# A change to a kernel

A Trainium2 kernel in raw Bass. Each change is traced through the code before it is run; then its result is given, and at the end why.

## The inputs

From the reference program:

~~~python
D_MODEL = 1024
BATCH = 1
SEQ = 256
DEPTH = 1
DEC_BATCH = 1
DEC_SEQ = 32
PAST_LEN = 256
CHUNK = 64
EPS = 1e-6
D_POOL = D_MODEL // 2
POOL_WINDOWS = (2, 4, 8, 16)
POOL_GROUPS = len(POOL_WINDOWS)
POOL_GW = D_POOL // POOL_GROUPS
POOL_OUT_GW = D_MODEL // POOL_GROUPS
POOL_PAD = max(POOL_WINDOWS) - 1
D_CONV = D_MODEL // 2
CONV_WIDTH = 31
CONV_PAD = CONV_WIDTH - 1
N_EXPERTS = 32
TOP_K = 4
D_FF = D_MODEL
SWIGLU_LIMIT = 7.0
SWIGLU_ALPHA = 1.702
D_IN = D_POOL + 2 * D_CONV
kernel_name = "hybrid_pool_conformer_moe_stream_step"
_drawn_inputs = setup_inputs
def setup_inputs(seed: int = 0) -> dict:
    key = jax.random.key(seed)
    ks = jax.random.split(key, 32)
    f32 = jnp.float32
    def nrm(k, shape, scale):
        return jax.random.normal(k, shape, f32) * scale
    D = D_MODEL
    return {
        "x_prompt": nrm(ks[0], (BATCH, SEQ, D), 1.0),
        "x_sample": nrm(ks[1], (DEC_BATCH, DEC_SEQ, D), 1.0),
        "state_pool": nrm(ks[2], (DEPTH, DEC_BATCH, POOL_PAD, D_POOL), 1.0),
        "state_conv": nrm(ks[3], (DEPTH, DEC_BATCH, CONV_PAD, D_CONV), 1.0),
        "c_prompt": nrm(ks[4], (BATCH, D), 1.0),
        "c_sample": nrm(ks[5], (DEC_BATCH, D), 1.0),
        "norm1_g": 1.0 + nrm(ks[6], (DEPTH, D), 0.02),
        "norm2_g": 1.0 + nrm(ks[7], (DEPTH, D), 0.02),
        "final_g": 1.0 + nrm(ks[8], (D,), 0.02),
        "w_ada": nrm(ks[9], (DEPTH, D, 6 * D), 0.3 * D ** -0.5),
        "b_ada": nrm(ks[10], (DEPTH, 6 * D), 0.02),
        "w_in": nrm(ks[11], (DEPTH, D, D_IN), D ** -0.5),
        "pool_w": nrm(ks[12], (DEPTH, POOL_GROUPS, POOL_GW, POOL_OUT_GW), POOL_GW ** -0.5),
        "pool_scale": 1.0 + nrm(ks[13], (DEPTH, D), 0.02),
        "conv_dw": nrm(ks[14], (DEPTH, CONV_WIDTH, D_CONV), CONV_WIDTH ** -0.5),
        "conv_b": nrm(ks[15], (DEPTH, D_CONV), 0.02),
        "conv_ln_g": 1.0 + nrm(ks[16], (DEPTH, D_CONV), 0.02),
        "conv_ln_b": nrm(ks[17], (DEPTH, D_CONV), 0.02),
        "conv_w_out": nrm(ks[18], (DEPTH, D_CONV, D), D_CONV ** -0.5),
        "gate_w": nrm(ks[19], (DEPTH, D, 2 * D), D ** -0.5),
        "gate_b": nrm(ks[20], (DEPTH, 2 * D), 0.02),
        "w_out": nrm(ks[21], (DEPTH, D, D), D ** -0.5),
        "router_w": nrm(ks[22], (DEPTH, D, N_EXPERTS), D ** -0.5),
        "router_b": nrm(ks[23], (DEPTH, N_EXPERTS), 0.01),
        "exp_w_gate": nrm(ks[24], (DEPTH, N_EXPERTS, D, D_FF), D ** -0.5),
        "exp_b_gate": nrm(ks[25], (DEPTH, N_EXPERTS, D_FF), 0.01),
        "exp_w_up": nrm(ks[26], (DEPTH, N_EXPERTS, D, D_FF), D ** -0.5),
        "exp_b_up": nrm(ks[27], (DEPTH, N_EXPERTS, D_FF), 0.01),
        "exp_w_down": nrm(ks[28], (DEPTH, N_EXPERTS, D_FF, D), D_FF ** -0.5),
        "exp_b_down": nrm(ks[29], (DEPTH, N_EXPERTS, D), 0.01),
    }
def setup_inputs(seed=0):
    import zlib
    import numpy as np
    out = dict(_drawn_inputs(seed))
    spreads = {}
    factors = {'state_pool': 3.946,
     'norm2_g': 4.665,
     'final_g': 8.887,
     'pool_scale': 7.116,
     'conv_b': 8.0,
     'conv_ln_g': 8.0,
     'conv_ln_b': 8.0,
     'gate_b': 8.0,
     'router_b': 4.356,
     'exp_b_gate': 31.609,
     'exp_b_up': 32.96,
     'exp_b_down': 64.0}
    for name, (base, spread) in spreads.items():
        noise = np.random.default_rng([zlib.crc32(name.encode()), seed]).standard_normal(out[name].shape)
        drawn = base * np.exp(spread * noise) if base else spread * noise
        out[name] = __import__('jax').numpy.asarray(drawn.astype(out[name].dtype))
    for name, factor in factors.items():
        out[name] = (out[name] * factor).astype(out[name].dtype)
    return out
~~~

## The kernel

This version passes the check below. Parts that the changes do not touch are left out, as marked.

~~~python
from contextlib import ExitStack
import concourse.bass as bass
from concourse import mybir
F32 = mybir.dt.float32
I32 = mybir.dt.int32
ALU = mybir.AluOpType
ACT = mybir.ActivationFunctionType
AX = mybir.AxisListType.X
P = 128
D = 1024
KD = D // P
NP_TOK, NS_TOK = 256, 32
TOK = NP_TOK + NS_TOK
TT = 3
ROWS = [P, P, NS_TOK]
EPS = 1e-6
WINDOWS = (2, 4, 8, 16)
POOL_PAD = max(WINDOWS) - 1
WIDTH = 31
CONV_PAD = WIDTH - 1
DC = D // 2
CT = DC // P
E = 32
TOPK = 4
LIMIT = 7.0
FAR = 3.4028234e38
ALPHA = 1.702
SLOTS = 64
MAX_ITEMS_E = -(-TOK // SLOTS)
MAX_ITEMS = E + TOPK * TOK // SLOTS
N_TAB = MAX_ITEMS + 2
HALF = 512
PSEG = [(POOL_PAD, 0, NP_TOK), (2 * POOL_PAD + NP_TOK, NP_TOK, NS_TOK)]
CSEG = [(CONV_PAD, 0, NP_TOK), (2 * CONV_PAD + NP_TOK, NP_TOK, NS_TOK)]
PEXT = TOK + 2 * POOL_PAD
CEXT = TOK + 2 * CONV_PAD
CW = CEXT - CONV_PAD
RING = 12
SLOT = 2 * D
PIECES = 12
FRONT = ([("ada", 0, k) for k in range(KD)] + [("in", c, 0) for c in (4, 2, 5, 3, 0, 1)]
         + [piece for c in range(8) for piece in (("gate", c, 0), ("ada", 1 + c // 4, 2 * c % 8), ("ada", 1 + c // 4, 2 * c % 8 + 1))]
         + [("pool", 0, 0)] + [("conv", h, 0) for h in range(2)] + [("out", q, h) for q in range(2) for h in range(2)])
N_FRONT = len(FRONT)
F_END = -(-N_FRONT // RING) * RING
USES = [len([f for f in range(N_FRONT) if f % RING == s]) for s in range(RING)]
CONV_SPLIT = 18
STATES_AT, MEAN_AT, VAR_AT = (1, 2), 5, 7
WO_BANK = (5, 6, 4, 5)
LAST_ORDER = (0, 2, 1)
ACC_BANK = (4, 7, 6, 5, 4, 7)
C_N1, C_GB, C_PS, C_CB, C_LG, C_LB, N_COLS = 0, 8, 24, 32, 36, 40, 44
def build(nc, x_prompt, x_sample, state_pool, state_conv, c_prompt, c_sample, norm1_g, norm2_g, final_g,
          w_ada, b_ada, w_in, pool_w, pool_scale, conv_dw, conv_b, conv_ln_g, conv_ln_b, conv_w_out,
          gate_w, gate_b, w_out, router_w, router_b, exp_w_gate, exp_b_gate, exp_w_up, exp_b_up,
          exp_w_down, exp_b_down, y_prompt, y_sample, new_pool_p, new_conv_p, new_pool_s, new_conv_s):
    with ExitStack() as ctx:
        def sb(name, shape, dt=F32):
            return ctx.enter_context(nc.sbuf_tensor(name, shape, dt))
        def sem(name):
            return ctx.enter_context(nc.semaphore(name))
        ring = sb("ring", [P, RING, SLOT])
        x = sb("x", [P, TT, D])
        h2 = sb("h2", [P, TT, D])
        ident = sb("ident", [P, P])
        before = sb("before", [P, P])
# ... lines 67 to 88 left out
        routed = sb("routed", [P, 2, TT, E + 1])
# ... lines 90 to 98 left out
        def view(start, *shape):
            n = 1
            for s in shape:
                n *= s
            a = arena[:, start:start + n]
            if len(shape) == 2:
                a = a.rearrange("p (a b) -> p a b", b=shape[1])
            return a
        hT = view(0, KD, TOK)
        gates = view(2304, 2 * KD, TOK)
        merged = view(6912, KD, TOK)
# ... lines 110 to 113 left out
        rows = view(12276, 3, HALF)
# ... lines 115 to 121 left out
        g1b = view(0, 2, D)
# ... lines 123 to 125 left out
        acc = view(2304, TT, D)
        xg = view(5376, HALF)
        xgT = view(5888, HALF)
        ohwT = view(6400, TT * P)
# ... lines 130 to 134 left out
        ysb = view(7424, HALF)
        oh = view(7936, TT, SLOTS)
        ohw = view(8320, TT, 2 * SLOTS)
        cmp = view(0, N_TAB, E)
        fgb = view(11640, D)
        wT = view(12664, TOK)
        bd_rows = view(13812, D)[0:E, :]
        bias_table = biases[0:E, :, :]
        ybuf = h2
        h2T = biases[:, :, :].rearrange("p a b -> p (a b)").rearrange("p (k n) -> p k n", k=KD)
        h2T_s = cT
        ln_mean, ln_var = view(6912, CW), view(6912 + CW, CW)
        bank = [ctx.enter_context(nc.psum_tensor(f"bank{i}", [P, HALF], F32)) for i in range(8)]
        slot_ld = [sem(f"slot_ld{s}") for s in range(RING)]
        piece_used = sem("piece_used")
# ... lines 150 to 159 left out
        bd_ld = sem("bd_ld")
# ... lines 161 to 170 left out
        cols_ready = sem("cols_ready")
# ... lines 172 to 178 left out
        xT_ev = sem("xT_ev")
        ada_mm = sem("ada_mm")
        rows_ready = sem("rows_ready")
# ... lines 182 to 209 left out
        cm_ev = sem("cm_ev")
        merged_ready = sem("merged_ready")
        h2_zero = sem("h2_zero")
        spread_ld = [sem("g1_ld"), sem("sh2_a2_ld"), sem("g2_ld")]
        rows_out = [sem("rows_out1"), sem("rows_out2")]
        wo_mm = sem("wo_mm")
        wo_ev = sem("wo_ev")
        x2_ready = sem("x2_ready")
        ssq2 = sem("ssq2")
        sqrt_ready = sem("sqrt_ready")
        mean2 = sem("mean2")
        h2_ready = sem("h2_ready")
        h2T_mm = sem("h2T_mm")
        h2T_ev = [sem("h2T_ev0"), sem("h2T_ev1")]
        hist0_ready = sem("hist0_ready")
        logit_mm = sem("logit_mm")
        shifted = sem("shifted")
        exp_ready = sem("exp_ready")
        sel_ready = sem("sel_ready")
        rank_mm = sem("rank_mm")
        w_ready = sem("w_ready")
        wT_mm = sem("wT_mm")
        wT_ev = sem("wT_ev")
        accb_mm = sem("accb_mm")
        acc_init = sem("acc_init")
        base_ready = sem("base_ready")
        owner_ready = sem("owner_ready")
        work_zero = sem("work_zero")
        oh_ready = sem("oh_ready")
        ohw_ready = sem("ohw_ready")
        xg_mm = sem("xg_mm")
        xg_ev = sem("xg_ev")
        xgT_mm = sem("xgT_mm")
        xgT_ev = sem("xgT_ev")
        ohwT_mm = sem("ohwT_mm")
        ohwT_ev = sem("ohwT_ev")
# ... lines 246 to 256 left out
        y_ev = sem("y_ev")
# ... lines 258 to 268 left out
        mod_rows = nc.dram_tensor("mod_rows", (2, 2, 2 * D), F32, kind="Internal").ap()
# ... lines 270 to 278 left out
        def front_piece(f):
            kind, a, b = FRONT[f]
            slot = ring[:, f % RING, :]
            if kind == "ada":
                return wada_v[b][:, 4 * HALF * a:4 * HALF * (a + 1)], slot
            if kind in ("in", "gate"):
                src = win_v if kind == "in" else gate_v
                return src[:, :, 256 * a:256 * (a + 1)], slot.rearrange("p (k n) -> p k n", k=KD)
            if kind == "pool":
                return poolw_v, slot[:, 0:D].rearrange("p (k n) -> p k n", k=CT)
            if kind == "conv":
                return convw_v[:, :, HALF * a:HALF * (a + 1)], slot.rearrange("p (k n) -> p k n", k=CT)
            return (wout_v[:, 4 * a:4 * a + 4, HALF * b:HALF * (b + 1)], slot.rearrange("p (k n) -> p k n", k=4))
        def front_ready(eng, f):
            eng.wait_ge(slot_ld[f % RING], 16 * (f // RING + 1))
        first_of = {}
# ... lines 295 to 300 left out
                     biases[0:CONV_PAD, 0, DC:D], biases[0:CONV_PAD, 0, 0:DC]]
        def last_bank(t, hh):
            return bank[5][32 * hh:32 * hh + 32, :] if t == 2 else bank[(6, 3)[t] + hh][:, :]
        def turned(eng, t, half):
            eng.wait_ge(h2T_mm, 2 * t + 1 + half)
            if t < 2:
                src = bank[2 * t + half][:, :].rearrange("p (k n) -> p k n", n=P)
                dst = h2T[:, 4 * half:4 * half + 4, P * t:P * (t + 1)]
            else:
                src = bank[(7, 3)[half]][:, 0:4 * NS_TOK].rearrange("p (k n) -> p k n", n=NS_TOK)
                dst = h2T_s[:, 4 * half:4 * half + 4, :]
            if half == 0:
                nc.scalar.activation(dst, src, ACT.Copy).then_inc(h2T_ev[0], 1)
            else:
                nc.vector.tensor_copy(dst, src).then_inc(h2T_ev[1], 1)
        block = ctx.enter_context(nc.Block())
        @block.sync
        def _(sp):
            sp.dma_start(x[:, 0:2, :], x_prompt[0].rearrange("(t p) d -> p t d", p=P)).then_inc(x_ld, 16)
            sp.dma_start(x[0:NS_TOK, 2, :], x_sample[0]).then_inc(x_ld, 16)
            for f in range(N_FRONT):
                if f >= RING:
                    sp.wait_ge(piece_used, f - RING + 1)
                src, dst = front_piece(f)
                sp.dma_start(dst, src).then_inc(slot_ld[f % RING], 16)
            def expert(e, last_use):
                for i in range(PIECES):
                    sp.wait_ge(piece_used, last_use(i))
                    w = (wg_v, wu_v, wd_v)[i // 4]
                    sp.dma_start(ring[:, i, :].rearrange("p (k n) -> p k n", k=2),
                                 w[e][:, 2 * (i % 4):2 * (i % 4) + 2, :]).then_inc(slot_ld[i], 16)
            expert(0, lambda i: max(f for f in range(N_FRONT) if f % RING == i) + 1)
            sp.wait_ge(base_ready, 1)
            with sp.Fori(1, E) as e:
                at = sp.value_load(base_i[0:1, bass.ds(e, 1)], min_val=1, max_val=MAX_ITEMS)
                expert(e, lambda i: at * PIECES + (F_END - PIECES + i + 1))
            sp.dma_start(fgb, final_g.rearrange("(a d) -> a d", a=1).broadcast_to([P, D])).then_inc(fg_ld, 16)
            for i, t in enumerate(LAST_ORDER):
                sp.wait_ge(y_ready, i + 1)
                dst = y_sample[0] if t == 2 else y_prompt[0, P * t:P * (t + 1), :]
                sp.dma_start(dst, ybuf[0:ROWS[t], t, :]).then_inc(stored, 16)
            sp.wait_ge(stored, 16 * (4 + TT))
        @block.gpsimd
        def _(pool):
            g = nc.gpsimd
            n = [0]
            def step(ins):
                n[0] += 1
                ins.then_inc(chain_p, 1)
                pool.wait_ge(chain_p, n[0])
# ... lines 351 to 388 left out
                    if t0 == 0:
                        step(ins)
                ins.then_inc(pooled_ready, 1)
            pool.wait_ge(h2_ready, TT)
            g.memset(ohwT, 0.0).then_inc(work_zero, 1)
            g.memset(ysb, 0.0).then_inc(work_zero, 1)
            pool.wait_ge(base_ready, 1)
            items = pool.value_load(base_i[0:1, E:E + 1], min_val=E, max_val=MAX_ITEMS)
            for i in range(PIECES):
# ... lines 398 to 406 left out
        def _(act):
# ... lines 408 to 493 left out
            def spread(buf, b, at, done):
                for gg, r in ((0, P), (1, NS_TOK)):
                    act.dma_start(buf[0:r, gg, :], mod_rows[b][gg:gg + 1, D * at:D * (at + 1)].broadcast_to([r, D])) \
                        .then_inc(done, 16)
# ... lines 498 to 505 left out
            act.wait_ge(rows_out[1], 64)
            spread(a2b, 1, 0, spread_ld[1])
            spread(g2b, 1, 1, spread_ld[2])
            for t in range(TT):
                r = ROWS[t]
                for hh in range(2):
                    act.wait_ge(x2_ready, 2 * t + hh + 1)
                    a.activation(h2[0:r, t, HALF * hh:HALF * (hh + 1)], x[0:r, t, HALF * hh:HALF * (hh + 1)],
                                 ACT.Square, accum_out=stat[0:r, 12 + 3 * hh + t:13 + 3 * hh + t]).then_inc(ssq2, 1)
                act.wait_ge(mean2, 2 + t)
                a.activation(stat[:, 4 + t:5 + t], stat[:, 8 + t:9 + t], ACT.Sqrt).then_inc(sqrt_ready, 1)
                if t == 0:
                    act.wait_ge(stored, 64)
                turned(act, t, 0)
            act.dma_start(bd_rows, exp_b_down[0]).then_inc(bd_ld, 16)
            act.wait_ge(logit_mm, 1)
            for j, src in enumerate((exp_b_gate, exp_b_up)):
                act.dma_start(bias_table[:, j, :], src[0]).then_inc(bias_ld, 16)
            act.wait_ge(shifted, 1)
            a.activation(rt[:, 5, :, :], rt[:, 4, :, :], ACT.Exp).then_inc(exp_ready, 1)
            act.wait_ge(wT_mm, 1)
            a.activation(wT[0:E, :], bank[6][0:E, 0:TOK], ACT.Copy).then_inc(wT_ev, 1)
            act.wait_ge(xg_mm, 1)
            a.activation(xg, bank[0][:, :], ACT.Copy).then_inc(xg_ev, 1)
            for i in range(2 * TT):
                r = ROWS[i // 2]
                act.wait_ge(accb_mm, i + 1)
                a.activation(acc[0:r, i // 2, HALF * (i % 2):HALF * (i % 2 + 1)], bank[ACC_BANK[i]][0:r, :],
                             ACT.Copy).then_inc(acc_init, 1)
                if i == 1:
                    act.wait_ge(xgT_mm, 1)
                    a.activation(xgT, bank[1][:, :], ACT.Copy).then_inc(xgT_ev, 1)
            for free in (y_ev, ohwT_ev):
                act.sem_inc(free, 1)
            act.wait_ge(base_ready, 1)
            items = act.value_load(base_i[0:1, E:E + 1], min_val=E, max_val=MAX_ITEMS)
            with act.Fori(0, items) as n:
# ... lines 543 to 561 left out
        def _(dve):
            v = nc.vector
            n = [0]
            def step(ins):
                n[0] += 1
                ins.then_inc(chain_v, 1)
                dve.wait_ge(chain_v, n[0])
            def rstd(sums, count):
                ins = v.tensor_scalar(stat[:, 8:11], sums, 1.0 / D, EPS, ALU.mult, ALU.add)
                ins.then_inc(mean2, 1)
                dve.wait_ge(sqrt_ready, count)
                step(v.reciprocal(stat[:, 4:7], stat[:, 4:7]))
# ... lines 574 to 620 left out
            def glu(tiles):
                for c in tiles:
                    m_in = c + 2 if c < 2 else c + 4
                    dve.wait_ge(in_mm, m_in + 1)
                    dve.wait_ge(sig_ready, c + 1)
                    for c0, t0, m in CSEG:
                        ins = v.tensor_tensor(uc_ext[:, c, c0:c0 + m], bank[m_in % 4][:, t0:t0 + m],
                                              sig_g[:, c, t0:t0 + m], ALU.mult)
                    ins.then_inc(u_ready, 1)
# ... lines 630 to 688 left out
            for m in range(KD):
                dve.wait_ge(cm_mm, m + 1)
                v.tensor_tensor(gates[:, KD + m, :], bank[m % 4][:, 0:TOK], gates[:, KD + m, :], ALU.mult).then_inc(cm_ev, 1)
                dve.wait_ge(cm_ev, m + 1)
                v.tensor_tensor(merged[:, m, :], merged[:, m, :], gates[:, KD + m, :], ALU.add).then_inc(merged_ready, 1)
            dve.wait_ge(h2_zero, 1)
            for t in range(TT):
                r, gg = ROWS[t], t // 2
                for hh in range(2):
                    i = 2 * t + hh
                    cs = slice(HALF * hh, HALF * (hh + 1))
                    part = view(13812 + HALF * hh, HALF)[0:r, :]
                    src = bank[6][32 * hh:32 * hh + 32, :] if t == 2 else bank[WO_BANK[i]][:, :]
                    if i == 0:
                        dve.wait_ge(spread_ld[0], 32)
                    dve.wait_ge(wo_mm, i + 1)
                    v.tensor_tensor(part, src, g1b[0:r, gg, cs], ALU.mult).then_inc(wo_ev, 1)
                    dve.wait_ge(wo_ev, i + 1)
                    v.tensor_tensor(x[0:r, t, cs], x[0:r, t, cs], part, ALU.add).then_inc(x2_ready, 1)
                dve.wait_ge(ssq2, 2 * t + 2)
                step(v.tensor_tensor(stat[:, t:t + 1], stat[:, 12 + t:13 + t], stat[:, 15 + t:16 + t], ALU.add))
                v.tensor_scalar(stat[:, 8 + t:9 + t], stat[:, t:t + 1], 1.0 / D, EPS, ALU.mult, ALU.add).then_inc(mean2, 1)
                dve.wait_ge(sqrt_ready, 2 + t)
                step(v.reciprocal(stat[:, 4 + t:5 + t], stat[:, 4 + t:5 + t]))
                if t == 0:
                    dve.wait_ge(spread_ld[1], 64)
                step(v.scalar_tensor_tensor(out=h2[0:r, t, :], in0=x[0:r, t, :], scalar=stat[0:r, 4 + t:5 + t],
                                            in1=a2b[0:r, gg, :], op0=ALU.mult, op1=ALU.mult))
                v.tensor_tensor(h2[0:r, t, :], h2[0:r, t, :], sh2b[0:r, gg, :], ALU.add).then_inc(h2_ready, 1)
                if t == 0:
                    step(v.memset(logit[:, :, :], 0.0))
                    dve.wait_ge(stored, 64)
                turned(dve, t, 1)
            def wide(ap):
                return ap.broadcast_to([P, TT, E])
            dve.wait_ge(logit_mm, 1)
            v.tensor_copy(logit[:, 0:2, :], bank[4][:, 0:2 * E].rearrange("p (t e) -> p t e", e=E))
            step(v.tensor_copy(logit[0:NS_TOK, 2, :], bank[4][0:NS_TOK, 2 * E:3 * E]))
# ... lines 727 to 739 left out
            step(v.reciprocal(stat[:, 27:30], stat[:, 24:27]))
            for t in range(TT):
                ins = v.tensor_scalar(routed[:, 1, t, 0:E], rt[:, 5, t, :], stat[:, 27 + t:28 + t], None, ALU.mult)
            ins.then_inc(w_ready, 1)
            dve.wait_ge(w_ready, 1)
            v.memset(routed[:, 1, :, E:E + 1], 0.0)
            v.memset(routed[:, 0, :, E:E + 1], -1.0)
# ... lines 747 to 755 left out
            def one_hot():
                for t in range(TT):
                    ins = v.tensor_scalar(oh[:, t, :], slot_no[:, 0, :], item_col[:, 0, t:t + 1], None, ALU.is_equal)
                ins.then_inc(oh_ready, 1)
# ... lines 760 to 788 left out
            def add_back(tiles, count):
                dve.wait_ge(scat_mm, count)
                for t in tiles:
                    r = ROWS[t]
                    for hh in range(2):
                        cs = slice(HALF * hh, HALF * (hh + 1))
                        src = bank[5][32 * hh:32 * hh + 32, :] if t == 2 else bank[6 + hh][:, :]
                        ins = v.tensor_tensor(acc[0:r, t, cs], acc[0:r, t, cs], src, ALU.add)
                ins.then_inc(scat_add, 1)
            with dve.Fori(0, items) as n_e:
                nxt = dve.value_load(owner_i[0:1, bass.ds(n_e + 1, 1)], min_val=0, max_val=E)
                dve.wait_ge(ohwT_mm, n_e + 1)
                for t in range(TT):
                    ins = v.tensor_scalar(ohw[:, t, :], both, item_col[:, 0, t:t + 1], item_col[:, 1, t:t + 1],
# ... lines 803 to 837 left out
            def last_results(i, t):
                r = ROWS[t]
                dve.wait_ge(last_mm, i + 1)
                for hh in range(2):
                    cs = slice(HALF * hh, HALF * (hh + 1))
                    v.tensor_tensor(acc[0:r, t, cs], last_bank(t, hh), g2b[0:r, t // 2, cs], ALU.mult).then_inc(last_mul, 1)
                for hh in range(2):
                    cs = slice(HALF * hh, HALF * (hh + 1))
                    dve.wait_ge(last_mul, 2 * i + hh + 1)
                    v.tensor_tensor(x[0:r, t, cs], x[0:r, t, cs], acc[0:r, t, cs], ALU.add).then_inc(x3_ready, 1)
            def finish(i, t):
                r = ROWS[t]
                dve.wait_ge(ssq3, 2 * i + 2)
                step(v.tensor_tensor(stat[:, t:t + 1], stat[:, 18 + t:19 + t], stat[:, 21 + t:22 + t], ALU.add))
                v.tensor_scalar(stat[:, 8 + t:9 + t], stat[:, t:t + 1], 1.0 / D, EPS, ALU.mult, ALU.add).then_inc(mean2, 1)
                dve.wait_ge(sqrt_ready, 2 + TT + i)
                step(v.reciprocal(stat[:, 4 + t:5 + t], stat[:, 4 + t:5 + t]))
                if i == 0:
                    dve.wait_ge(fg_ld, 16)
                v.scalar_tensor_tensor(out=ybuf[0:r, t, :], in0=x[0:r, t, :], scalar=stat[0:r, 4 + t:5 + t],
                                       in1=fgb[0:r, :], op0=ALU.mult, op1=ALU.mult).then_inc(y_ready, 1)
# ... lines 859 to 863 left out
        @block.tensor
        def _(pe):
            mm, tr = nc.tensor.matmul, nc.tensor.transpose
            pe.wait_ge(const, 4)
            pe.wait_ge(c_ld, 32)
            tr(bank[5][:, 0:2 * KD], c_stage[:, :], ident[0:2 * KD, 0:2 * KD]).then_inc(cT1, 1)
            def modulation(b, out, ks, used_before=0):
                for k in ks:
# ... lines 872 to 901 left out
            for r in range(4):
                ins = tr(bank[7][:, P * r:P * (r + 1)], rows[:, 0, P * r:P * (r + 1)], ident[:, :])
            ins.then_inc(modT, 1)
            pe.wait_ge(xT_ev, KD)
            for n in range(12):
                f = first_of[("in", (4, 2, 5, 3, 0, 1)[n // 2])]
                w = front_piece(f)[1]
# ... lines 909 to 990 left out
            for m in range(KD):
# ... lines 992 to 998 left out
                for c in range(CT):
# ... lines 1000 to 1003 left out
                    elif c == 0 and m == 4:
                        ins.then_inc(piece_used, 1)
                ins.then_inc(cm_mm, 1)
            pe.wait_ge(merged_ready, KD)
            f = first_of[("out", 0)]
            for t in range(2):
                for hh in range(2):
                    i = 2 * t + hh
                    if i == 0:
                        pe.wait_ge(rows_ready, 3)
                    elif i == 3:
                        pe.wait_ge(wo_ev, 1)
                    for k in range(KD):
                        if k % 4 == 0:
                            front_ready(pe, f + 2 * (k // 4) + hh)
                        w = front_piece(f + 2 * (k // 4) + hh)[1]
                        ins = mm(bank[WO_BANK[i]][:, :], merged[:, k, P * t:P * (t + 1)], w[:, k % 4, :],
                                 start=(k == 0), stop=(k == KD - 1))
                        if i == 0 and k == 0:
                            ins.then_inc(piece_used, 1)
                    ins.then_inc(wo_mm, 1)
            def turn(t):
                r = ROWS[t]
                pe.wait_ge(h2_ready, t + 1)
                pe.wait_ge(cm_ev, KD)
                for half in range(2):
                    for k in range(4 * half, 4 * half + 4):
                        out = bank[2 * t + half if t < 2 else (7, 3)[half]][:, r * (k % 4):r * (k % 4 + 1)]
                        ins = tr(out, h2[0:r, t, P * k:P * (k + 1)], ident[0:r, 0:r])
                        if t == 1 and k == 0:
                            ins.then_inc(piece_used, 2 + F_END - N_FRONT - 1)
                    ins.then_inc(h2T_mm, 1)
            def logits(t):
                r = ROWS[t]
                out = bank[4][0:r, E * t:E * (t + 1)]
                for half in range(2):
                    pe.wait_ge(h2T_ev[half], t + 1)
                for k in range(KD):
                    lhs = h2T[:, k, P * t:P * t + r] if t < 2 else h2T_s[:, k, :]
                    mm(out, lhs, rw[:, k, :], start=(k == 0), stop=False)
                return mm(out, ones[0:1, 0:r], rb[:, :], start=False, stop=True)
            turn(0)
            pe.wait_ge(wo_ev, 2)
            for k in range(KD):
                for hh in range(2):
                    w = front_piece(f + 2 * (k // 4) + hh)[1]
                    ins = mm(bank[6][32 * hh:32 * hh + 32, :], merged[:, k, 2 * P:TOK], w[:, k % 4, :],
                             start=(k == 0), stop=(k == KD - 1), skip_group_check=True)
                if k == 3:
                    ins.then_inc(piece_used, 2)
            ins.then_inc(wo_mm, 2)
            turn(1)
            pe.wait_ge(router_ld, 32)
            pe.wait_ge(wo_ev, 3)
            logits(0)
            logits(1)
            turn(2)
            logits(2).then_inc(logit_mm, 1)
            pe.wait_ge(sel_ready, 1)
            for t in range(TT):
                r = ROWS[t]
# ... lines 1065 to 1069 left out
                ins = mm(bank[5][:, 3 * E:4 * E], ones[0:ROWS[s], :], rt[0:ROWS[s], 7, s, :], start=(s == 0), stop=(s == 2))
            ins.then_inc(rank_mm, 1)
            pe.wait_ge(w_ready, 1)
            pe.wait_ge(wo_ev, 2 * TT)
            for t in range(TT):
                r = ROWS[t]
                ins = tr(bank[6][0:E, P * t:P * t + r], routed[0:r, 1, t, 0:E], ident[0:r, 0:r])
            ins.then_inc(wT_mm, 1)
            def gather(n_next, before_used=None):
                pe.wait_ge(oh_ready, n_next + 1)
                if not isinstance(n_next, int):
                    pe.wait_ge(xg_ev, n_next)
                for t in range(TT):
                    for hh in range(2):
                        ins = mm(bank[0][64 * hh:64 * hh + 64, :], oh[:, t, :],
                                 h2[:, t, HALF * hh:HALF * (hh + 1)], start=(t == 0), stop=(t == TT - 1),
                                 skip_group_check=True)
                        if t == 0 and hh == 0 and before_used:
                            ins.then_inc(before_used, 1)
                ins.then_inc(xg_mm, 1)
            def turn_tokens(n_next):
                pe.wait_ge(xg_ev, n_next + 1)
                for j in range(4):
                    ins = tr(bank[1][:, P * j:P * (j + 1)], xg[:, P * j:P * (j + 1)], ident[:, :])
                ins.then_inc(xgT_mm, 1)
            def product(out, lhs, n_i, c0, done, mid=None):
                for k in range(KD):
                    s = c0 + k // 2
                    if k % 2 == 0:
                        pe.wait_ge(weights_ready, n_i * PIECES + (s + 1))
                    for hh in range(2):
                        ins = mm(out[64 * hh:64 * hh + 64, :], lhs(k),
                                 ring[:, s, D * (k % 2) + HALF * hh:D * (k % 2) + HALF * (hh + 1)],
                                 start=(done is y_mm and k == 0), stop=(done is y_mm and k == KD - 1) or k == KD - 1,
                                 skip_group_check=True)
                    if k % 2 and k != KD - 1:
                        ins.then_inc(piece_used, 1)
                    if k == 3 and mid:
                        mid()
                ins.then_inc(done, 1)
            def bias(out, row, before_used=None):
                for hh in range(2):
                    ins = mm(out[64 * hh:64 * hh + 64, :], mine[:, :],
                             bias_table[:, row, HALF * hh:HALF * (hh + 1)], start=True, stop=False, skip_group_check=True)
                    if hh == 0 and before_used:
                        ins.then_inc(before_used, 1)
            def half_of(buf, k):
                return buf[:, P * (k % 4) + 64 * (k // 4):P * (k % 4) + 64 * (k // 4) + 64]
            def scatter(tiles, group, before_used=None):
                if not isinstance(group, int):
                    pe.wait_ge(scat_add, group + 1)
                for t in tiles:
                    for hh in range(2):
                        out = bank[5][32 * hh:32 * hh + 32, :] if t == 2 else bank[6 + hh][:, :]
                        ins = mm(out, ohwT[64 * hh:64 * hh + 64, P * t:P * t + ROWS[t]],
                                 ysb[64 * hh:64 * hh + 64, :], start=True, stop=True, skip_group_check=True)
                        if hh == 0 and t == tiles[0] and before_used:
                            ins.then_inc(before_used, 1)
                ins.then_inc(scat_mm, 1)
            gather(0)
            pe.wait_ge(wT_ev, 1)
            pe.wait_ge(bd_ld, 16)
            for i in range(2 * TT):
                r = ROWS[i // 2]
                if i >= 4:
                    pe.wait_ge(acc_init, i - 3)
                mm(bank[ACC_BANK[i]][0:r, :], wT[0:E, P * (i // 2):P * (i // 2) + r],
                   bd_rows[:, HALF * (i % 2):HALF * (i % 2 + 1)], start=True, stop=True).then_inc(accb_mm, 1)
                if i == 1:
                    turn_tokens(0)
            pe.wait_ge(base_ready, 1)
            pe.sem_inc(ohwT_mm, 1)
            items = pe.value_load(base_i[0:1, E:E + 1], min_val=E, max_val=MAX_ITEMS)
            with pe.Fori(0, items) as n:
                pe.wait_ge(xgT_ev, n + 1)
                pe.wait_ge(gate_read, n + 1)
                pe.wait_ge(bias_ld, 32)
                pe.wait_ge(mine_ready, n + 1)
                bias(bank[3], 0, piece_used)
                product(bank[3], lambda k: half_of(xgT, k), n, 0, gate_done)
                pe.wait_ge(work_zero, 2)
                pe.wait_ge(acc_init, 2 * TT)
                pe.wait_ge(y_ev, n + 1)
                pe.wait_ge(ohwT_ev, n + 1)
                scatter((0, 2), n * 2, piece_used)
                pe.wait_ge(up_read, n + 1)
# ... lines 1156 to 1166 left out
                def turn_ohw():
                    pe.wait_ge(ohw_ready, n + 1)
                    pe.wait_ge(xgT_ev, n + 2)
                    for t in range(TT):
                        ins = tr(bank[1][:, P * t:P * (t + 1)], ohw[:, t, :], ident[:, :])
                    ins.then_inc(ohwT_mm, 1)
# ... lines 1173 to 1182 left out
_INS = ["x_prompt", "x_sample", "state_pool", "state_conv", "c_prompt", "c_sample", "norm1_g", "norm2_g", "final_g",
# ... lines 1184 to 1186 left out
_OUTS = [(1, 256, 1024), (1, 32, 1024), (1, 1, 15, 512), (1, 1, 30, 512), (1, 1, 15, 512), (1, 1, 30, 512)]
def kernel(**inputs):
# ... lines 1189 to 1194 left out
    for name in _INS:
        a = _np.ascontiguousarray(inputs[name])
        arrays[f"in_{name}"] = a
        args.append(nc.dram_tensor(f"in_{name}", a.shape, _mybir.dt.from_np(a.dtype), kind="ExternalInput").ap())
    for i, shape in enumerate(_OUTS):
        args.append(nc.dram_tensor(f"out_{i}", shape, _mybir.dt.float32, kind="ExternalOutput").ap())
# ... lines 1201 to 1204 left out
~~~

## The check

Each version is built for the chip and then run in the instruction-level simulator with its race detector on. The run must end, and the outputs must be finite and agree with the reference within bounds. A version can fail by a data race, a semaphore race, a deadlock, NaN or inf, wrong values, a read of memory that it has not written, or a refusal by the build. The simulator fills memory that was never written with NaN and refuses most reads of bytes that still belong to an earlier tile. The race detector takes semaphore waits and drains, with what follows from them, as order. Queue order serves between TensorE's matmuls and transposes, except in the row-tile case below; on another engine it does not order a compute instruction's write after an earlier compute instruction's read, whatever the distance. It also counts as data races, when nothing orders them, two engines on one PSUM bank and 32-partition quadrant, reads included; two matmuls from different row tiles of one tiling mode into one bank and quadrant; and two Pool instructions in which different Q7 cores both read or both write the same 16 partitions, the cores being counted from each operand's start partition. A wait on an engine's compute instruction covers its earlier compute instructions. Most reads of SBUF or PSUM bytes last written under another tensor's name are refused, padding included.

## Change 1, to the kernel above

~~~diff
--- before.py
+++ after.py
@@ -40,15 +40,16 @@
 PIECES = 12
 FRONT = ([("ada", 0, k) for k in range(KD)] + [("in", c, 0) for c in (4, 2, 5, 3, 0, 1)]
          + [piece for c in range(8) for piece in (("gate", c, 0), ("ada", 1 + c // 4, 2 * c % 8), ("ada", 1 + c // 4, 2 * c % 8 + 1))]
-         + [("pool", 0, 0)] + [("conv", h, 0) for h in range(2)] + [("out", q, h) for q in range(2) for h in range(2)])
+         + [("pool", 0, 0)] + [("conv", h, 0) for h in range(2)] + [("out", q, h) for h in range(2) for q in range(2)])
 N_FRONT = len(FRONT)
 F_END = -(-N_FRONT // RING) * RING
 USES = [len([f for f in range(N_FRONT) if f % RING == s]) for s in range(RING)]
 CONV_SPLIT = 18
 STATES_AT, MEAN_AT, VAR_AT = (1, 2), 5, 7
-WO_BANK = (5, 6, 4, 5)
 LAST_ORDER = (0, 2, 1)
-ACC_BANK = (4, 7, 6, 5, 4, 7)
+OUT_ORDER = (0, 2, 1)
+WO_BANK = ((4, 5), (7, 6), (6, 6))
+H2T_BANK = ((0, 1), (0, 1), (2, 3))
 C_N1, C_GB, C_PS, C_CB, C_LG, C_LB, N_COLS = 0, 8, 24, 32, 36, 40, 44
 def build(nc, x_prompt, x_sample, state_pool, state_conv, c_prompt, c_sample, norm1_g, norm2_g, final_g,
           w_ada, b_ada, w_in, pool_w, pool_scale, conv_dw, conv_b, conv_ln_g, conv_ln_b, conv_w_out,
@@ -137,8 +138,6 @@
         ohw = view(8320, TT, 2 * SLOTS)
         cmp = view(0, N_TAB, E)
         fgb = view(11640, D)
-        wT = view(12664, TOK)
-        bd_rows = view(13812, D)[0:E, :]
         bias_table = biases[0:E, :, :]
         ybuf = h2
         h2T = biases[:, :, :].rearrange("p a b -> p (a b)").rearrange("p (k n) -> p k n", k=KD)
@@ -214,6 +213,7 @@
         rows_out = [sem("rows_out1"), sem("rows_out2")]
         wo_mm = sem("wo_mm")
         wo_ev = sem("wo_ev")
+        x_part = sem("x_part")
         x2_ready = sem("x2_ready")
         ssq2 = sem("ssq2")
         sqrt_ready = sem("sqrt_ready")
@@ -228,13 +228,10 @@
         sel_ready = sem("sel_ready")
         rank_mm = sem("rank_mm")
         w_ready = sem("w_ready")
-        wT_mm = sem("wT_mm")
-        wT_ev = sem("wT_ev")
-        accb_mm = sem("accb_mm")
-        acc_init = sem("acc_init")
         base_ready = sem("base_ready")
         owner_ready = sem("owner_ready")
         work_zero = sem("work_zero")
+        acc_zero = sem("acc_zero")
         oh_ready = sem("oh_ready")
         ohw_ready = sem("ohw_ready")
         xg_mm = sem("xg_mm")
@@ -301,14 +298,11 @@
                      biases[0:CONV_PAD, 0, DC:D], biases[0:CONV_PAD, 0, 0:DC]]
         def last_bank(t, hh):
             return bank[5][32 * hh:32 * hh + 32, :] if t == 2 else bank[(6, 3)[t] + hh][:, :]
-        def turned(eng, t, half):
-            eng.wait_ge(h2T_mm, 2 * t + 1 + half)
-            if t < 2:
-                src = bank[2 * t + half][:, :].rearrange("p (k n) -> p k n", n=P)
-                dst = h2T[:, 4 * half:4 * half + 4, P * t:P * (t + 1)]
-            else:
-                src = bank[(7, 3)[half]][:, 0:4 * NS_TOK].rearrange("p (k n) -> p k n", n=NS_TOK)
-                dst = h2T_s[:, 4 * half:4 * half + 4, :]
+        def turned(eng, i, t, half):
+            eng.wait_ge(h2T_mm, 2 * i + 1 + half)
+            r = ROWS[t]
+            src = bank[H2T_BANK[t][half]][:, 0:4 * r].rearrange("p (k n) -> p k n", n=r)
+            dst = h2T_s[:, 4 * half:4 * half + 4, :] if t == 2 else h2T[:, 4 * half:4 * half + 4, P * t:P * (t + 1)]
             if half == 0:
                 nc.scalar.activation(dst, src, ACT.Copy).then_inc(h2T_ev[0], 1)
             else:
@@ -389,9 +383,11 @@
                     if t0 == 0:
                         step(ins)
                 ins.then_inc(pooled_ready, 1)
+            pool.wait_ge(wo_mm, 5)
+            g.memset(ysb, 0.0).then_inc(work_zero, 1)
+            g.memset(ohw, 0.0).then_inc(work_zero, 1)
             pool.wait_ge(h2_ready, TT)
-            g.memset(ohwT, 0.0).then_inc(work_zero, 1)
-            g.memset(ysb, 0.0).then_inc(work_zero, 1)
+            g.memset(acc, 0.0).then_inc(acc_zero, 1)
             pool.wait_ge(base_ready, 1)
             items = pool.value_load(base_i[0:1, E:E + 1], min_val=E, max_val=MAX_ITEMS)
             for i in range(PIECES):
@@ -506,37 +502,32 @@
             act.wait_ge(rows_out[1], 64)
             spread(a2b, 1, 0, spread_ld[1])
             spread(g2b, 1, 1, spread_ld[2])
-            for t in range(TT):
+            for i, t in enumerate(OUT_ORDER):
                 r = ROWS[t]
                 for hh in range(2):
-                    act.wait_ge(x2_ready, 2 * t + hh + 1)
+                    act.wait_ge(x2_ready, 2 * i + hh + 1)
                     a.activation(h2[0:r, t, HALF * hh:HALF * (hh + 1)], x[0:r, t, HALF * hh:HALF * (hh + 1)],
                                  ACT.Square, accum_out=stat[0:r, 12 + 3 * hh + t:13 + 3 * hh + t]).then_inc(ssq2, 1)
-                act.wait_ge(mean2, 2 + t)
+                act.wait_ge(mean2, 2 + i)
                 a.activation(stat[:, 4 + t:5 + t], stat[:, 8 + t:9 + t], ACT.Sqrt).then_inc(sqrt_ready, 1)
-                if t == 0:
+                if i == 0:
                     act.wait_ge(stored, 64)
-                turned(act, t, 0)
-            act.dma_start(bd_rows, exp_b_down[0]).then_inc(bd_ld, 16)
+                turned(act, i, t, 0)
+            act.wait_ge(work_zero, 1)
+            for hh in range(2):
+                act.dma_start(ysb[64 * hh:64 * hh + E, :], exp_b_down[0][:, HALF * hh:HALF * (hh + 1)]).then_inc(bd_ld, 16)
             act.wait_ge(logit_mm, 1)
             for j, src in enumerate((exp_b_gate, exp_b_up)):
                 act.dma_start(bias_table[:, j, :], src[0]).then_inc(bias_ld, 16)
             act.wait_ge(shifted, 1)
             a.activation(rt[:, 5, :, :], rt[:, 4, :, :], ACT.Exp).then_inc(exp_ready, 1)
-            act.wait_ge(wT_mm, 1)
-            a.activation(wT[0:E, :], bank[6][0:E, 0:TOK], ACT.Copy).then_inc(wT_ev, 1)
+            act.wait_ge(ohwT_mm, 1)
+            a.activation(ohwT, bank[1][:, 0:TT * P], ACT.Copy).then_inc(ohwT_ev, 1)
             act.wait_ge(xg_mm, 1)
             a.activation(xg, bank[0][:, :], ACT.Copy).then_inc(xg_ev, 1)
-            for i in range(2 * TT):
-                r = ROWS[i // 2]
-                act.wait_ge(accb_mm, i + 1)
-                a.activation(acc[0:r, i // 2, HALF * (i % 2):HALF * (i % 2 + 1)], bank[ACC_BANK[i]][0:r, :],
-                             ACT.Copy).then_inc(acc_init, 1)
-                if i == 1:
-                    act.wait_ge(xgT_mm, 1)
-                    a.activation(xgT, bank[1][:, :], ACT.Copy).then_inc(xgT_ev, 1)
-            for free in (y_ev, ohwT_ev):
-                act.sem_inc(free, 1)
+            act.wait_ge(xgT_mm, 1)
+            a.activation(xgT, bank[1][:, :], ACT.Copy).then_inc(xgT_ev, 1)
+            act.sem_inc(y_ev, 1)
             act.wait_ge(base_ready, 1)
             items = act.value_load(base_i[0:1, E:E + 1], min_val=E, max_val=MAX_ITEMS)
             with act.Fori(0, items) as n:
@@ -692,33 +683,40 @@
                 dve.wait_ge(cm_ev, m + 1)
                 v.tensor_tensor(merged[:, m, :], merged[:, m, :], gates[:, KD + m, :], ALU.add).then_inc(merged_ready, 1)
             dve.wait_ge(h2_zero, 1)
-            for t in range(TT):
+            wo_reads = [0]
+            def add_output(t, hh, src, done):
+                r, gg, cs = ROWS[t], t // 2, slice(HALF * hh, HALF * (hh + 1))
+                part = view(13812 + HALF * hh, HALF)[0:r, :]
+                v.tensor_tensor(part, src, g1b[0:r, gg, cs], ALU.mult).then_inc(wo_ev, 1)
+                wo_reads[0] += 1
+                dve.wait_ge(wo_ev, wo_reads[0])
+                v.tensor_tensor(x[0:r, t, cs], x[0:r, t, cs], part, ALU.add).then_inc(done, 1)
+            for i, t in enumerate(OUT_ORDER):
                 r, gg = ROWS[t], t // 2
+                if i == 0:
+                    dve.wait_ge(spread_ld[0], 32)
                 for hh in range(2):
-                    i = 2 * t + hh
-                    cs = slice(HALF * hh, HALF * (hh + 1))
-                    part = view(13812 + HALF * hh, HALF)[0:r, :]
-                    src = bank[6][32 * hh:32 * hh + 32, :] if t == 2 else bank[WO_BANK[i]][:, :]
-                    if i == 0:
-                        dve.wait_ge(spread_ld[0], 32)
-                    dve.wait_ge(wo_mm, i + 1)
-                    v.tensor_tensor(part, src, g1b[0:r, gg, cs], ALU.mult).then_inc(wo_ev, 1)
-                    dve.wait_ge(wo_ev, i + 1)
-                    v.tensor_tensor(x[0:r, t, cs], x[0:r, t, cs], part, ALU.add).then_inc(x2_ready, 1)
-                dve.wait_ge(ssq2, 2 * t + 2)
+                    dve.wait_ge(wo_mm, (1 + hh, 3, 4 + hh)[i])
+                    if t == 2:
+                        add_output(t, hh, bank[6][64 * hh:64 * hh + 32, :], x_part)
+                        dve.wait_ge(x_part, hh + 1)
+                        add_output(t, hh, bank[6][64 * hh + 32:64 * hh + 64, :], x2_ready)
+                    else:
+                        add_output(t, hh, bank[WO_BANK[t][hh]][:, :], x2_ready)
+                dve.wait_ge(ssq2, 2 * i + 2)
                 step(v.tensor_tensor(stat[:, t:t + 1], stat[:, 12 + t:13 + t], stat[:, 15 + t:16 + t], ALU.add))
                 v.tensor_scalar(stat[:, 8 + t:9 + t], stat[:, t:t + 1], 1.0 / D, EPS, ALU.mult, ALU.add).then_inc(mean2, 1)
-                dve.wait_ge(sqrt_ready, 2 + t)
+                dve.wait_ge(sqrt_ready, 2 + i)
                 step(v.reciprocal(stat[:, 4 + t:5 + t], stat[:, 4 + t:5 + t]))
-                if t == 0:
+                if i == 0:
                     dve.wait_ge(spread_ld[1], 64)
                 step(v.scalar_tensor_tensor(out=h2[0:r, t, :], in0=x[0:r, t, :], scalar=stat[0:r, 4 + t:5 + t],
                                             in1=a2b[0:r, gg, :], op0=ALU.mult, op1=ALU.mult))
                 v.tensor_tensor(h2[0:r, t, :], h2[0:r, t, :], sh2b[0:r, gg, :], ALU.add).then_inc(h2_ready, 1)
-                if t == 0:
+                if i == 0:
                     step(v.memset(logit[:, :, :], 0.0))
                     dve.wait_ge(stored, 64)
-                turned(dve, t, 1)
+                turned(dve, i, t, 1)
             def wide(ap):
                 return ap.broadcast_to([P, TT, E])
             dve.wait_ge(logit_mm, 1)
@@ -740,7 +738,10 @@
             step(v.reciprocal(stat[:, 27:30], stat[:, 24:27]))
             for t in range(TT):
                 ins = v.tensor_scalar(routed[:, 1, t, 0:E], rt[:, 5, t, :], stat[:, 27 + t:28 + t], None, ALU.mult)
-            ins.then_inc(w_ready, 1)
+            step(ins)
+            dve.wait_ge(work_zero, 2)
+            v.tensor_copy(ohw[:, :, 0:E], routed[:, 1, :, 0:E])
+            v.tensor_copy(ohw[:, :, SLOTS:SLOTS + E], routed[:, 1, :, 0:E]).then_inc(w_ready, 1)
             dve.wait_ge(w_ready, 1)
             v.memset(routed[:, 1, :, E:E + 1], 0.0)
             v.memset(routed[:, 0, :, E:E + 1], -1.0)
@@ -795,6 +796,7 @@
                         src = bank[5][32 * hh:32 * hh + 32, :] if t == 2 else bank[6 + hh][:, :]
                         ins = v.tensor_tensor(acc[0:r, t, cs], acc[0:r, t, cs], src, ALU.add)
                 ins.then_inc(scat_add, 1)
+            dve.wait_ge(acc_zero, 1)
             with dve.Fori(0, items) as n_e:
                 nxt = dve.value_load(owner_i[0:1, bass.ds(n_e + 1, 1)], min_val=0, max_val=E)
                 dve.wait_ge(ohwT_mm, n_e + 1)
@@ -864,6 +866,9 @@
         @block.tensor
         def _(pe):
             mm, tr = nc.tensor.matmul, nc.tensor.transpose
+            def keep_warm(count, out, src):
+                for _ in range(count):
+                    mm(out, ident[:, :], src, start=True, stop=True)
             pe.wait_ge(const, 4)
             pe.wait_ge(c_ld, 32)
             tr(bank[5][:, 0:2 * KD], c_stage[:, :], ident[0:2 * KD, 0:2 * KD]).then_inc(cT1, 1)
@@ -902,6 +907,8 @@
             for r in range(4):
                 ins = tr(bank[7][:, P * r:P * (r + 1)], rows[:, 0, P * r:P * (r + 1)], ident[:, :])
             ins.then_inc(modT, 1)
+            pe.wait_ge(xT_ev, KD)
+            keep_warm(3, bank[3][:, :], rows[:, 0, :])
             pe.wait_ge(xT_ev, KD)
             for n in range(12):
                 f = first_of[("in", (4, 2, 5, 3, 0, 1)[n // 2])]
@@ -1004,61 +1011,64 @@
                     elif c == 0 and m == 4:
                         ins.then_inc(piece_used, 1)
                 ins.then_inc(cm_mm, 1)
-            pe.wait_ge(merged_ready, KD)
-            f = first_of[("out", 0)]
-            for t in range(2):
-                for hh in range(2):
-                    i = 2 * t + hh
-                    if i == 0:
-                        pe.wait_ge(rows_ready, 3)
-                    elif i == 3:
-                        pe.wait_ge(wo_ev, 1)
-                    for k in range(KD):
-                        if k % 4 == 0:
-                            front_ready(pe, f + 2 * (k // 4) + hh)
-                        w = front_piece(f + 2 * (k // 4) + hh)[1]
-                        ins = mm(bank[WO_BANK[i]][:, :], merged[:, k, P * t:P * (t + 1)], w[:, k % 4, :],
-                                 start=(k == 0), stop=(k == KD - 1))
-                        if i == 0 and k == 0:
-                            ins.then_inc(piece_used, 1)
-                    ins.then_inc(wo_mm, 1)
-            def turn(t):
+            def piece(hh, k):
+                f = first_of[("out", 0)] + 2 * hh + k // 4
+                front_ready(pe, f)
+                return front_piece(f)[1][:, k % 4, :]
+            def out_half(t, hh, used_before):
+                for k in range(KD):
+                    w = piece(hh, k)
+                    if t == 0 and hh == 0:
+                        pe.wait_ge(merged_ready, k + 1)
+                    ins = mm(bank[WO_BANK[t][hh]][:, :], merged[:, k, P * t:P * (t + 1)], w, start=(k == 0), stop=(k == KD - 1))
+                    if k == 0 and used_before:
+                        ins.then_inc(piece_used, used_before)
+                ins.then_inc(wo_mm, 1)
+            def turn(i, t):
                 r = ROWS[t]
-                pe.wait_ge(h2_ready, t + 1)
-                pe.wait_ge(cm_ev, KD)
+                pe.wait_ge(h2_ready, i + 1)
                 for half in range(2):
+                    if t == 1:
+                        pe.wait_ge(h2T_ev[half], 1)
                     for k in range(4 * half, 4 * half + 4):
-                        out = bank[2 * t + half if t < 2 else (7, 3)[half]][:, r * (k % 4):r * (k % 4 + 1)]
-                        ins = tr(out, h2[0:r, t, P * k:P * (k + 1)], ident[0:r, 0:r])
+                        ins = tr(bank[H2T_BANK[t][half]][:, r * (k % 4):r * (k % 4 + 1)], h2[0:r, t, P * k:P * (k + 1)],
+                                 ident[0:r, 0:r])
                         if t == 1 and k == 0:
                             ins.then_inc(piece_used, 2 + F_END - N_FRONT - 1)
                     ins.then_inc(h2T_mm, 1)
-            def logits(t):
+            pe.wait_ge(rows_ready, 3)
+            out_half(0, 0, 1)
+            out_half(0, 1, 0)
+            for k in range(0, KD, 2):
+                for hh in range(2):
+                    for odd in range(2):
+                        q = 2 * hh + odd
+                        w = piece(hh, k + odd)
+                        ins = mm(bank[6][32 * q:32 * q + 32, :], merged[:, k + odd, 2 * P:TOK], w,
+                                 start=(k == 0), stop=(k == KD - 2), skip_group_check=True)
+            ins.then_inc(wo_mm, 1)
+            out_half(1, 0, 0)
+            pe.wait_ge(cm_ev, KD)
+            turn(0, 0)
+            pe.wait_ge(wo_ev, 6)
+            out_half(1, 1, 2)
+            turn(1, 2)
+            def logits(i, t):
                 r = ROWS[t]
                 out = bank[4][0:r, E * t:E * (t + 1)]
                 for half in range(2):
-                    pe.wait_ge(h2T_ev[half], t + 1)
+                    pe.wait_ge(h2T_ev[half], i + 1)
                 for k in range(KD):
                     lhs = h2T[:, k, P * t:P * t + r] if t < 2 else h2T_s[:, k, :]
                     mm(out, lhs, rw[:, k, :], start=(k == 0), stop=False)
                 return mm(out, ones[0:1, 0:r], rb[:, :], start=False, stop=True)
-            turn(0)
-            pe.wait_ge(wo_ev, 2)
-            for k in range(KD):
-                for hh in range(2):
-                    w = front_piece(f + 2 * (k // 4) + hh)[1]
-                    ins = mm(bank[6][32 * hh:32 * hh + 32, :], merged[:, k, 2 * P:TOK], w[:, k % 4, :],
-                             start=(k == 0), stop=(k == KD - 1), skip_group_check=True)
-                if k == 3:
-                    ins.then_inc(piece_used, 2)
-            ins.then_inc(wo_mm, 2)
-            turn(1)
             pe.wait_ge(router_ld, 32)
-            pe.wait_ge(wo_ev, 3)
-            logits(0)
-            logits(1)
-            turn(2)
-            logits(2).then_inc(logit_mm, 1)
+            logits(0, 0)
+            logits(1, 2)
+            keep_warm(3, bank[2][:, :], h2[:, 0, 0:HALF])
+            turn(2, 1)
+            logits(2, 1).then_inc(logit_mm, 1)
+            keep_warm(2, bank[2][:, :], h2[:, 0, 0:HALF])
             pe.wait_ge(sel_ready, 1)
             for t in range(TT):
                 r = ROWS[t]
@@ -1070,11 +1080,10 @@
                 ins = mm(bank[5][:, 3 * E:4 * E], ones[0:ROWS[s], :], rt[0:ROWS[s], 7, s, :], start=(s == 0), stop=(s == 2))
             ins.then_inc(rank_mm, 1)
             pe.wait_ge(w_ready, 1)
-            pe.wait_ge(wo_ev, 2 * TT)
             for t in range(TT):
-                r = ROWS[t]
-                ins = tr(bank[6][0:E, P * t:P * t + r], routed[0:r, 1, t, 0:E], ident[0:r, 0:r])
-            ins.then_inc(wT_mm, 1)
+                ins = tr(bank[1][:, P * t:P * (t + 1)], ohw[:, t, :], ident[:, :])
+            ins.then_inc(ohwT_mm, 1)
+            keep_warm(2, bank[2][:, :], h2[:, 0, 0:HALF])
             def gather(n_next, before_used=None):
                 pe.wait_ge(oh_ready, n_next + 1)
                 if not isinstance(n_next, int):
@@ -1127,18 +1136,9 @@
                             ins.then_inc(before_used, 1)
                 ins.then_inc(scat_mm, 1)
             gather(0)
-            pe.wait_ge(wT_ev, 1)
-            pe.wait_ge(bd_ld, 16)
-            for i in range(2 * TT):
-                r = ROWS[i // 2]
-                if i >= 4:
-                    pe.wait_ge(acc_init, i - 3)
-                mm(bank[ACC_BANK[i]][0:r, :], wT[0:E, P * (i // 2):P * (i // 2) + r],
-                   bd_rows[:, HALF * (i % 2):HALF * (i % 2 + 1)], start=True, stop=True).then_inc(accb_mm, 1)
-                if i == 1:
-                    turn_tokens(0)
+            pe.wait_ge(ohwT_ev, 1)
+            turn_tokens(0)
             pe.wait_ge(base_ready, 1)
-            pe.sem_inc(ohwT_mm, 1)
             items = pe.value_load(base_i[0:1, E:E + 1], min_val=E, max_val=MAX_ITEMS)
             with pe.Fori(0, items) as n:
                 pe.wait_ge(xgT_ev, n + 1)
@@ -1147,8 +1147,7 @@
                 pe.wait_ge(mine_ready, n + 1)
                 bias(bank[3], 0, piece_used)
                 product(bank[3], lambda k: half_of(xgT, k), n, 0, gate_done)
-                pe.wait_ge(work_zero, 2)
-                pe.wait_ge(acc_init, 2 * TT)
+                pe.wait_ge(bd_ld, 32)
                 pe.wait_ge(y_ev, n + 1)
                 pe.wait_ge(ohwT_ev, n + 1)
                 scatter((0, 2), n * 2, piece_used)
~~~

### Trace

1. The hunks, in order.
   - `FRONT` lists the out pieces h-major. `WO_BANK` becomes a table per tile; `OUT_ORDER` and `H2T_BANK` are new; `ACC_BANK` goes.
   - Views `wT` and `bd_rows` go. Semaphores `x_part` and `acc_zero` arrive; `wT_mm`, `wT_ev`, `accb_mm`, `acc_init` go.
   - `turned` takes i and t.
   - Pool clears `ysb` and `ohw` after `wo_mm` 5 and `acc` after `h2_ready` 3.
   - ACT follows `OUT_ORDER`, loads b_down into `ysb`, and copies bank 1 to `ohwT`.
   - DVE: `add_output`, four partial sums for the sample tile, weights copied to `ohw`, a wait on `acc_zero`.
   - PE: `keep_warm` on banks 3 and 2, `out_half`, reordered turns and logits, transposes of `ohw`, no accb matmuls.

2. Piece indices. 8+6+24+1+2+4 = 45 pieces, so out is f = 41..44 in slots 5..8. With the new order they are (q,h) = (0,0),(1,0),(0,1),(1,1). `f = first_of[("out", 0)] + 2 * hh + k // 4` gives hh=0: 41, 42 and hh=1: 43, 44, which matches, provided `first_of` keeps the first index. Its filling is left out, but the removed code used the same base for the first of two equal keys.

3. `piece_used`. Does a release come before the last reader? `out_half(0, 0, 1)` brings it to 41. `out_half(1, 1, 2)` adds 2 at its k=0, giving 43 and freeing 41 and 42. Their readers are `out_half(0,0)`, the sample loop and `out_half(1,0)`, all issued earlier on PE, whose matmuls complete in program order as the Trainium skill's TensorE page states. `turn(2, 1)` adds 2+48-45-1 = 4, giving 47; the first `bias` makes 48 = F_END. Expert 0's waits 42..45 for slots 5..8 are met in order.

4. Output banks. Tile 0 writes banks 4 and 5, the sample bank 6, tile 1 banks 7 and 6. Bank 6 is rewritten after `pe.wait_ge(wo_ev, 6)`: tile 0 gives 2 and the sample 4, so every sample read is done. Bank 7 has no direct wait; its variance reads feed the normalised conv input of the cm products, hence `merged_ready` 8, and `rows_ready` 3 covers the modulation sums. Bank 4 may now be written at `merged_ready` 1 rather than 8. Could an old reader remain? `merged_ready` 1 covers all earlier DVE work, and cm m=0 already needs the normalised conv on ACT. The gate evacuations' banks are in left-out lines, so nothing printed shows a reader open.

5. Sample sums. For k=0,2,4,6 and odd 0/1, quadrant q = 2*hh+odd gets pieces k+odd. Start is true at k=0 for both odd values, so each quadrant opens its own group. The PSUM page clears bits per bank and written quadrant, so the four groups in bank 6 stay independent; the column tiles are 0/32/64/96 with K=128, one row tile. DVE adds partitions 64hh..64hh+32 and the next 32, the correct pair for that half.

6. `part` and x. For the sample, part is multiplied, added to x with `x_part`, and `dve.wait_ge(x_part, hh + 1)` stands before the second multiply, so write-after-read on `part` and the x chain both have waits. Across tiles, `ssq2` 2i+2 follows ACT's wait on `x2_ready` 2i+2. Counts: wo_mm 1, 2 | 3 | 4, 5 match PE's issue order; x2_ready gets two per tile.

7. Turns. `turn(0,0)` writes banks 0, 1 after `cm_ev` 8. `turn(1,2)` writes banks 2, 3, also free. `turn(2,1)` reuses 0, 1 after `h2T_ev[half]` 1, the evacuation of i=0. `h2_ready` i+1 follows the same order on DVE. Logits in bank 4 come after `wo_ev` 6, so tile 0's read is over. A cycle? PE's wo_ev 6 needs DVE past `turned` of i=0, which needs h2T_mm 2, issued just before. DVE i=1 then waits h2T_mm 4, after `out_half(1,1)`, which needs only wo_ev 6. No cycle forms.

8. `keep_warm`. Bank 3: preceded by `xT_ev` 8; `rows[:, 0, :]` was just read in full by the transposes, so its writer is already ordered before this read. Later reuse of that arena stretch is only visible at `fgb`, loaded far later behind `piece_used`. Bank 2: `logits(1, 2)` waited `h2T_ev[0]` 2, so ACT has left it; nothing reads the dummy result, and h2 tile 0 is complete.

9. Pool clears moved early. `ysb` 7424..7936 and `ohw` 8320..8704 lie in merged 6912..9216. wo_mm 5 is the last matmul reading merged. Could a2b or sh2b share those bytes? Formerly the a2b load had to finish before `turn(0)`, while merged was still to be read for the sample; such an overlap would have broken that order. `acc` 2304..5376 lies over gates, last read by DVE before `h2_ready` 3.

10. The bias path replacing accb. `ohw` columns 0..31 and 64..95 hold the expert weights, the remainder zero after `work_zero` 2. Transposing gives ohwT rows 0..31 and 64..95. The DMA fills ysb rows 0..31 with b_down's first half and 64..95 with the second, after `work_zero` 1; the rest is zero. Scatter at n=0 multiplies rows 64hh..64hh+63 into half hh: exactly the weighted b_down, added to a zeroed `acc` behind `acc_zero`. `bd_ld` 32 counts both DMAs. Rows 32..127 of tile 2 come from logits memset to 0, and scatter reads just 32 of its columns.

11. Order around it. `step(ins)` precedes the copies; `w_ready` 1 follows the second copy and gates both PE and the later memset of `routed`. Bank 1: tile 1's evacuation is implied by logits(2,1); `ohwT_ev` 1 precedes `turn_tokens(0)`. ACT waits ohwT_mm, xg_mm, xgT_mm in PE's own order. DVE's first loop write of `ohw` waits ohwT_mm 1, now a real transpose. So the removed sem_incs on ohwT_mm and ohwT_ev are replaced one for one; y_ev keeps its own.

12. Removed waits. `acc_init` 6 guarded banks 4..7 from accb, which no longer exist. `wo_ev` 6 at the routing transposes guarded bank 6; scatter's use of 6 and 7 follows `h2_ready` 3, thus all wo reads. Bank 5's rank reads precede `base_ready`. PE's `work_zero` 2 is carried by bd_ld for ysb, while ohwT is fully written by ACT.

13. Weighing. No printed line leaves a hazard. The riskiest new access is the early write of bank 4, closed as far as visible by `pe.wait_ge(merged_ready, k + 1)` with `rows_ready` 3; next is `ysb` over merged, closed by `pool.wait_ge(wo_mm, 5)`. The forecast is a pass, with residual doubt over left-out bank and arena users.

Verdict before the run: it passes the check (chance of passing: 78 in 100).

### Result

The version passed the check.

## Why change 1 passed

A near version failed with a data race:

~~~text
RaceCondition: Single-core race (core 0)
READ(h2) without proper synchronization with prior op WRITE(h2) which is DVE instruction #19, but this READ is only synchronized with DVE instructions through #17.
Prior Instruction I-712 : DVE Memset wait:S[cols_ready]>=1 out=[dt.float32@h2_set:[[3072, 128], [348, 4], [1, 30]]] mode=Const constant=0  update:S[hist0_ready]++1
Current Instruction I-1512 :  PE Matmult wait:S[xT_ev]>=8 out=[dt.float32@bank3_set:[[512, 128], [1, 512]]] in=[dt.float32@h2_set:[[3072, 128], [1, 512]], dt.float32@ident_set:[[128, 128], [1, 128]]] start_tensor_calc=True stop_tensor_calc=True tile_size=(128, 128) tile_position=(0, 0) 
~~~

From that version to this one:

~~~diff
--- before.py
+++ after.py
@@ -867,7 +867,7 @@
         def _(pe):
             mm, tr = nc.tensor.matmul, nc.tensor.transpose
-            def keep_warm(count, out):
+            def keep_warm(count, out, src):
                 for _ in range(count):
-                    mm(out, ident[:, :], h2[:, 0, 0:HALF], start=True, stop=True)
+                    mm(out, ident[:, :], src, start=True, stop=True)
             pe.wait_ge(const, 4)
             pe.wait_ge(c_ld, 32)
@@ -909,5 +909,5 @@
             ins.then_inc(modT, 1)
             pe.wait_ge(xT_ev, KD)
-            keep_warm(3, bank[3][:, :])
+            keep_warm(3, bank[3][:, :], rows[:, 0, :])
             pe.wait_ge(xT_ev, KD)
             for n in range(12):
@@ -1066,8 +1066,8 @@
             logits(0, 0)
             logits(1, 2)
-            keep_warm(3, bank[2][:, :])
+            keep_warm(3, bank[2][:, :], h2[:, 0, 0:HALF])
             turn(2, 1)
             logits(2, 1).then_inc(logit_mm, 1)
-            keep_warm(2, bank[2][:, :])
+            keep_warm(2, bank[2][:, :], h2[:, 0, 0:HALF])
             pe.wait_ge(sel_ready, 1)
             for t in range(TT):
@@ -1084,5 +1084,5 @@
                 ins = tr(bank[1][:, P * t:P * (t + 1)], ohw[:, t, :], ident[:, :])
             ins.then_inc(ohwT_mm, 1)
-            keep_warm(2, bank[2][:, :])
+            keep_warm(2, bank[2][:, :], h2[:, 0, 0:HALF])
             def gather(n_next, before_used=None):
                 pe.wait_ge(oh_ready, n_next + 1)
~~~

The easiest place to break is the first `keep_warm` call, inserted before the `in` products, because its dummy matmul needs a source whose last writer is already ordered before it at that early point. `keep_warm(3, bank[3][:, :], rows[:, 0, :])` takes bytes that the four `tr(bank[7][:, P * r:P * (r + 1)], rows[:, 0, P * r:P * (r + 1)], ...)` just above read in full (4 x 128 = 512), so whatever ordered those bytes' writer before the transposes orders it before this read too.

The near version hard-wired `h2[:, 0, 0:HALF]`. Its message names the pair: DVE Memset I-712, writing under `h2` (4 x 30 columns at stride 348) with `hist0_ready`, and PE Matmult I-1512 into bank 3, waiting `xT_ev` >= 8. The read is synchronized with DVE only through instruction #17; the memset is #19. The rule, from the message and the stated check, is that a read on another engine needs a wait covering the write, even when its result is discarded.

The later calls keep `h2`, safely: `turn(0, 0)` has already waited `h2_ready` >= 1, which comes after the memset on DVE and after tile 0's final write. Their bank 2 is free because `logits(1, 2)` waits `h2T_ev[0]` >= 2.

On a chip. No chip run of this version is shown, and a pass in the simulator leaves that open.

The trace in hindsight. The forecast was right. Step 8 decided it: it checked the source of each dummy matmul, finding `rows` already read by the transposes and `h2` tile 0 complete. Step 13 nevertheless ranked the early bank 4 write as riskiest; the near version broke at the first `keep_warm`.

One statement is too strong. Step 7: "which needs only wo_ev 6". `out_half(1, 1, 2)` also calls `front_ready` through `piece`; those waits were already met by `out_half(0, 1, 0)` on pieces 43 and 44, so no cycle follows.

Steps 4 and 12 (old readers of banks 4, 5 and 7), step 8 (earlier users of bank 3) and step 9 (arena neighbours) rested partly on left-out lines; the pass settles them for the simulator.

To carry over. When dummy matmuls are added to keep TensorE busy, check each call's source as a real read: some wait already met on TensorE must cover the last writer of those bytes at that place, even if the product is thrown away.
